# A change to a kernel

A Trainium2 kernel in raw Bass. Each change is traced through the code before it is run; then its result is given, and at the end why.

## The inputs

From the reference program:

~~~python
D_MODEL = 1024
BATCH = 1
SEQ = 512
DEPTH = 1
MLA_HEADS = 8
MLA_NOPE = 64
MLA_ROPE = 32
MLA_V = 64
MLA_QK = MLA_NOPE + MLA_ROPE
MLA_Q_RANK = 384
MLA_KV_RANK = 256
ROPE_THETA = 10000.0
NSA_HEADS = 8
NSA_KV_HEADS = 2
NSA_GROUP = NSA_HEADS // NSA_KV_HEADS
NSA_HEAD_DIM = 64
N_BRANCH = 3
CMP_BLOCK = 32
CMP_STRIDE = 16
CMP_HIDDEN = 128
SEL_BLOCK = 64
SEL_TOP_N = 16
WINDOW = 512
FORCE_SCORE = 1e4
REL_BUCKETS = 32
REL_MAX_DIST = 128
D_FF = 4 * D_MODEL
Q_BLOCK = 128
SEL_Q_BLOCK = 64
EPS = 1e-6
MLA_OUT = MLA_HEADS * MLA_V
NSA_OUT = NSA_HEADS * NSA_HEAD_DIM
MIX_WIDTH = MLA_OUT + NSA_OUT
IN_SPLIT_SIZES = (MLA_Q_RANK, MLA_KV_RANK, MLA_ROPE, NSA_HEADS * NSA_HEAD_DIM,
                  2 * N_BRANCH * NSA_KV_HEADS * NSA_HEAD_DIM, N_BRANCH * NSA_HEADS)
D_IN = sum(IN_SPLIT_SIZES)
kernel_name = "hymba_mla_nsa_hybrid_block"
_drawn_inputs = setup_inputs
def setup_inputs(seed: int = 0) -> dict:
    key = jax.random.key(seed)
    ks = jax.random.split(key, 21)
    L = DEPTH
    def nrm(k, shape, scale):
        return jax.random.normal(k, shape, jnp.float32) * scale
    def gain(k, shape):
        return 1.0 + 0.01 * jax.random.normal(k, shape, jnp.float32)
    return {
        "x": nrm(ks[0], (BATCH, SEQ, D_MODEL), 1.0),
        "ln1_g": gain(ks[1], (L, D_MODEL)),
        "w_in": nrm(ks[2], (L, D_MODEL, D_IN), D_MODEL ** -0.5),
        "mla_cq_norm_g": gain(ks[3], (L, MLA_Q_RANK)),
        "mla_ckv_norm_g": gain(ks[4], (L, MLA_KV_RANK)),
        "mla_w_uq": nrm(ks[5], (L, MLA_Q_RANK, MLA_HEADS * MLA_QK), MLA_Q_RANK ** -0.5),
        "mla_w_ukv": nrm(ks[6], (L, MLA_KV_RANK, MLA_HEADS * (MLA_NOPE + MLA_V)), MLA_KV_RANK ** -0.5),
        "mla_q_gain": gain(ks[7], (L, MLA_QK)),
        "mla_k_gain": gain(ks[8], (L, MLA_QK)),
        "nsa_q_gain": gain(ks[9], (L, NSA_HEAD_DIM)),
        "nsa_k_gain": gain(ks[10], (L, N_BRANCH, NSA_HEAD_DIM)),
        "nsa_cmp_pe": nrm(ks[11], (L, 2, CMP_BLOCK, NSA_HEAD_DIM), 0.1),
        "nsa_cmp_w1": nrm(ks[12], (L, 2, CMP_BLOCK * NSA_HEAD_DIM, CMP_HIDDEN), (CMP_BLOCK * NSA_HEAD_DIM) ** -0.5),
        "nsa_cmp_w2": nrm(ks[13], (L, 2, CMP_HIDDEN, NSA_HEAD_DIM), CMP_HIDDEN ** -0.5),
        "rel_bias": nrm(ks[14], (REL_BUCKETS, NSA_HEADS), 0.5),
        "grp_norm_mla": gain(ks[15], (L, MLA_OUT)),
        "grp_norm_nsa": gain(ks[16], (L, NSA_OUT)),
        "w_o": nrm(ks[17], (L, MIX_WIDTH, D_MODEL), MIX_WIDTH ** -0.5),
        "ln2_g": gain(ks[18], (L, D_MODEL)),
        "w_up": nrm(ks[19], (L, D_MODEL, D_FF), D_MODEL ** -0.5),
        "w_down": nrm(ks[20], (L, D_FF, D_MODEL), D_FF ** -0.5),
    }
def setup_inputs(seed=0):
    import zlib
    import numpy as np
    out = dict(_drawn_inputs(seed))
    spreads = {}
    factors = {'ln1_g': 4.749,
     'mla_cq_norm_g': 8.0,
     'mla_ckv_norm_g': 7.623,
     'mla_q_gain': 8.0,
     'mla_k_gain': 8.0,
     'nsa_q_gain': 8.0,
     'nsa_k_gain': 8.0,
     'grp_norm_mla': 8.0,
     'grp_norm_nsa': 8.0,
     'ln2_g': 7.643}
    for name, (base, spread) in spreads.items():
        noise = np.random.default_rng([zlib.crc32(name.encode()), seed]).standard_normal(out[name].shape)
        drawn = base * np.exp(spread * noise) if base else spread * noise
        out[name] = __import__('jax').numpy.asarray(drawn.astype(out[name].dtype))
    for name, factor in factors.items():
        out[name] = (out[name] * factor).astype(out[name].dtype)
    return out
~~~

## The kernel

This version passes the check below. Parts that the changes do not touch are left out, as marked.

~~~python
from contextlib import ExitStack
import concourse.bass as bass
import numpy as np
from concourse import mybir
F32 = mybir.dt.float32
F32R = mybir.dt.float32r
ALU = mybir.AluOpType
ACT = mybir.ActivationFunctionType
AX = mybir.AxisListType
P = 128
D_MODEL, SEQ, D_FF = 1024, 512, 4096
NT = SEQ // P
KD = D_MODEL // P
HEADS = 8
NOPE, ROPE, QK, VD = 64, 32, 96, 64
Q_RANK, KV_RANK = 384, 256
# ... lines 17 to 25 left out
IN_BLOCKS = {
    "cq": [(0, Q_RANK)],
    "ckv": [(Q_RANK, KV_RANK + ROPE)],
    "nq": [(Q_RANK + KV_RANK + ROPE, HEADS * HD)],
# ... lines 30 to 35 left out
def weight_pieces():
    out = []
    def add(what, count, width, split=True, first=0):
        out.extend((what, i, width, split) for i in range(first, count))
# ... lines 40 to 42 left out
    add("nq", 2, 2 * BLOCK_COLS["nq"])
    add("ukv", KV_RANK // P, HEADS * (NOPE + VD))
    add("nq", 4, 2 * BLOCK_COLS["nq"], first=2)
# ... lines 46 to 64 left out
class Signal:
    def __init__(self, nc, ctx, name, known, step=1):
        self.sem = ctx.enter_context(nc.semaphore(name))
        self.name, self.known, self.step, self.count = name, known, step, 0
    def mark(self, key=0):
        self.count += self.step
        self.known[self.name, key] = self.count
        return self.sem, self.step
    def at(self, key=0):
        return self.sem, self.known.get((self.name, key), self.step)
UNITS = [("mla", t, h) for t in range(NT) for h in range(HEADS)]
N_MLA = len(UNITS)
for _b, _t in (("sel", 3), ("win", 3), ("sel", 2), ("win", 2), ("cmp", 3), ("sel", 1), ("cmp", 2), ("win", 1), ("cmp", 1),
               ("sel", 0), ("win", 0), ("cmp", 0)):
    UNITS += [(_b, _t, h) for h in range(1 if _b == "cmp" else HEADS)]
OUTS = list(dict.fromkeys(u[0:2] for u in UNITS))
QK_ROWS = [(b, t) for b in ("uq", "ukv") for t in range(NT)]
TURN_AT = {4: QK_ROWS[-2], 8: QK_ROWS[-1]}
HEADS_AT = {1: QK_ROWS[-2], 5: QK_ROWS[-1]}
# ... lines 84 to 86 left out
WO_UNITS = [28, 28, 29, 29, 31, 31, 32, 32, 32, 33, 33, 34, 36, 37, 38, 41, 46, 47, 49, 52, 54, 56, 56, 57, 64, 68, 70, 72]
WO_AT = {}
for _n, _u in enumerate(WO_UNITS):
    WO_AT.setdefault(_u, []).append((*WO_JOBS[_n // 2], _n % 2))
LN2_AT = {3: (56, 60, 62), 2: (62, 68, 69)}
STARTED = 3
WO_LAST = {0: NT - 1, 1: 0}
WO_SPLIT = {0: 17 - N_MLA, 1: 27 - N_MLA, 2: 30 - N_MLA, 3: 20, 4: 29, 5: 38, 6: 40, 7: 42}
ROWS = [(b, t) for b in ("nkv", "cmp") for t in range(NT)]
def unit_of(row, piece_):
    return 2 + (4 * row + piece_) * 27 // 32
ROW_END = [unit_of(r, 3) for r in range(len(ROWS))]
NORM_AT = {ROW_END[0]: ("nkv", 0), ROW_END[1]: ("nkv", 1), 9: ("nq", 3), ROW_END[2]: ("nkv", 2), ROW_END[3]: ("nkv", 3),
           16: ("nq", 2), 19: ("nq", 1), 22: ("nq", 0)}
NORMS = list(NORM_AT.values())
# ... lines 102 to 108 stand in the diff
    i = SQUARE_USERS.index(key)
    return SQUARE_USERS[i - 1] if i else None
PAIR_KEYS = {ROW_END[4 + t] + 1: t for t in range(NT)}
PAIR_QUERIES = {25: 3, N_MLA + 13: 2, N_MLA + 23: 1, N_MLA + 46: 0}
DENSE = [("cq", t) for t in range(NT)] + [("ckv", t) for t in range(NT)]
DENSE += [("uq", t, c) for t in range(NT) for c in range(2)]
DENSE += [("ukv", t, c) for t in range(NT) for c in range(2)]
DENSE += [("nkv", t) for t in range(NT)] + [("cmp", t) for t in range(NT)]
DENSE += [("wo", *job) for job in WO_JOBS]
for _h in range(2):
    DENSE += [("up", _h, f) for f in range(UP_HALF)]
    DENSE += [("down", _h, c, i) for c in range(2) for i in range(UP_HALF // 2)]
def last_user(piece):
    what, i, _, _ = PIECES[piece]
    if what in ("uq", "ukv"):
        return (what, NT - 1, 1)
    if what == "wo":
        return ("wo", i // 4, WO_LAST[i // 4], i // 2 % 2)
    if what[0] == "up":
        return (*what, i)
    if what[0] == "down":
        return (*what, i)
# ... lines 131 to 135 left out
for _m, _n in enumerate(SPLITS[RING:]):
# ... lines 137 to 140 left out
    if _what == "wo":
        SPLIT_AT_UNIT.setdefault(N_MLA + WO_SPLIT[PIECES[_n][1]], []).append(_n)
    elif _g == ("wo", 0, NT - 1, 1):
        SPLIT_AT_UNIT.setdefault(N_MLA + 58, []).append(_n)
# ... lines 145 to 151 left out
def out_of(n):
    return OUTS.index(UNITS[n][0:2])
# ... lines 154 to 161 left out
def build(nc, a, out, known):
    with ExitStack() as ctx:
        base = (nc.sbuf_base + 63) // 64 * 64
        top = [base]
        def place(name, cols, dt=F32, at=None, parts=P):
            off = top[0] if at is None else at
            if at is None:
                top[0] += cols * 4
            assert off + cols * 4 <= nc.sbuf_usable_end, (name, off)
            return nc.alloc_sbuf_tensor_at(name, [parts, cols], dt, offset=off)[:, :]
# ... lines 172 to 178 left out
        w_lo = place("w_lo", RING * 1024, F32R).rearrange("p (s n) -> p s n", s=RING)
        act_hi = place("act_hi", KD * SEQ, F32R).rearrange("p (k s) -> p k s", k=KD)
        act_lo = place("act_lo", KD * SEQ, F32R).rearrange("p (k s) -> p k s", k=KD)
        r_mla = top[0]
        m_q = place("m_q", NT * HEADS * P).rearrange("p (t h s) -> p t h s", t=NT, h=HEADS)
        m_k = place("m_k", HEADS * SEQ).rearrange("p (h s) -> p h s", h=HEADS)
        m_v = place("m_v", NT * HEADS * VD).rearrange("p (t n) -> p t n", t=NT)
        n_q = place("n_q", 4 * SEQ).rearrange("p (r s) -> p r s", r=4)
        r_nk = top[0]
        n_k = place("n_k", 2 * SEQ).rearrange("p (b s) -> p b s", b=2)
        n_v = place("n_v", NT * 2 * P).rearrange("p (t b n) -> p t b n", t=NT, b=2)
        r_bias = top[0]
        bias = place("bias", HEADS * SEQ).rearrange("p (h s) -> p h s", h=HEADS)
        r_bias_c = top[0]
        bias_c = place("bias_c", NT * 2 * P).rearrange("p (t g n) -> p t g n", t=NT, g=2)
# ... lines 194 to 199 stand in the diff
        pt_far = place("pt_far", 4 * 512, at=base).rearrange("p (b n) -> p b n", b=4)
        ot_sum = place("ot_sum", P)
        raw_all = place("raw_row", 2 * 512)
        raw_row = raw_all.rearrange("p (b n) -> p b n", b=2)
        raw_cmp = raw_all.rearrange("p (t n) -> p t n", t=NT)
        square = place("square", 512)
        r_onsa = top[0]
        o_nsa = place("o_nsa", 2 * 512).rearrange("p (b n) -> p b n", b=2)
        r_mask = top[0] + 4 * CONST_AT["mask"][0]
        consts = place("consts", CONST_COLS)
        kr = place("kr", NT * ROPE).rearrange("p (t n) -> p t n", t=NT)
        gates = place("gates", NT * 24).rearrange("p (t n) -> p t n", t=NT)
        stats = place("stats", 385)
        tab_q = place("tab_q", NT * 128, at=r_onsa).rearrange("p (t n) -> p t n", t=NT)
        tab_k = place("tab_k", NT * 128, at=r_onsa + 2048).rearrange("p (t n) -> p t n", t=NT)
        ot_hi = [place(f"ot_hi{t}", 512, F32R, at=r_mla + 4096 * t).rearrange("p (c s) -> p c s", c=4) for t in range(NT)]
        ot_lo = [place(f"ot_lo{t}", 512, F32R, at=r_mla + 4096 * t + 2048).rearrange("p (c s) -> p c s", c=4) for t in range(NT)]
        gain_row = place("gain_row", D_MODEL, at=r_mla, parts=1)
        c_row = place("c_row", NT * (Q_RANK + KV_RANK), at=r_mla + 4096).rearrange("p (t n) -> p t n", t=NT)
        r_mk = r_mla + NT * HEADS * P * 4
# ... lines 220 to 228 left out
        qk_row = place("qk_row", 2 * HEADS * QK, at=base).rearrange("p (b n) -> p b n", b=2)
        qk_out = place("qk_out", HEADS * QK, at=base + 6144)
        qk_sq = place("qk_sq", HEADS * QK, at=base + 9216)
        rope_t = place("rope_t", HEADS * ROPE, at=base + 12288)
        nq_row = place("nq_row", 512, at=base + 13312)
# ... lines 234 to 243 left out
        q_pairs = {t: place(f"q_pairs{t}", HEADS * P, F32R, at=r).rearrange("p (h s) -> p h s", h=HEADS)
                   for t, r in ((3, base + 8192), (2, r_mv + 4096), (1, r_mv), (0, r_mv + 4096))}
        mix_row = place("mix_row", 2 * 512, at=r_mla).rearrange("p (b n) -> p b n", b=2)
        gate_t = place("gate_t", SEQ, at=r_bias_c, parts=24)
        z_buf = place("z_buf", 3 * 2 * 2 * N_CMP, at=r_mask).rearrange("p (a b n) -> p a b n", a=3, b=2)
        a_hi = place("a_hi", UP_HALF * SEQ, F32R, at=r_mla).rearrange("p (f s) -> p f s", f=UP_HALF)
        a_lo = place("a_lo", UP_HALF * SEQ, F32R, at=r_mla + UP_HALF * SEQ * 4).rearrange("p (f s) -> p f s", f=UP_HALF)
# ... lines 251 to 277 left out
        D, T, S, O = banks[0:2], banks[2:4], banks[4:6], banks[6:8]
# ... lines 279 to 289 left out
        dense_done, turned = signal("dense_done"), signal("turned")
        scores, mixed = signal("scores"), signal("mixed")
        pair_hi, pair_lo = signal("pair_hi"), signal("pair_lo")
        squares, copied, turn_hi = signal("squares"), signal("copied"), signal("turn_hi")
        probs, relu_done, a_hi_done = signal("probs"), signal("relu_done"), signal("a_hi_done")
        ot_copied, ot_rest, normed = signal("ot_copied"), signal("ot_rest"), signal("normed")
        act_pt, exp_small = signal("act_pt"), signal("exp_small")
        summed, scaled, turn_lo = signal("summed"), signal("scaled"), signal("turn_lo")
        lows, dve_pt, o_used = signal("lows"), signal("dve_pt"), signal("o_used")
# ... lines 299 to 305 left out
            return known.get(("bank", kind, key), 0)
        def raw_free(n):
            what, i, _, split = PIECES[n]
            if split:
                return lo_done.at(n)
            return turned.at(("hid", i // 2)) if i % 2 else taps_used.at(n)
        def used_by(n):
            what, i, _, _ = PIECES[n]
            last = {"uq": Q_RANK // P, "ukv": KV_RANK // P, "wo": 2}.get(what, 4)
            if what[0] == "up":
                return dense_done.at((*what, i))
            if what[0] == "down":
                return mixed.at((*what, NT - 1)) if i == UP_HALF // 2 - 1 else piece_used.at(n)
            if i % last < last - 1:
                return piece_used.at(n)
# ... lines 321 to 326 stand in the diff
            return pt_half[:, n % 4, :] if UNITS[n][1] < 2 else pt_far[:, n % 4, :]
        def pt_last(n):
            if n < N_MLA:
                return n - 4 if n >= 4 else None
            return n - 2 if n >= N_MLA + 2 else 2 * HEADS - 1
        def product_of(n):
            return mixed.at(n | 1 if n < N_MLA else n)
        def latent_bank(t):
            return (S + O)[t]
        def down_banks(half, c):
            return (D + T) if (half + c) % 2 == 0 else (S + O)
        def backwards(tiles):
            return tiles[:, :, ::-1]
        block = ctx.enter_context(nc.Block())
        @block.sync
        def _(sp):
# ... lines 343 to 345 left out
            for n, (what, i, width, split) in enumerate(PIECES):
# ... lines 347 to 351 left out
                if n == X_AGAIN:
                    sp.wait_ge(*scaled.at(("nq", 0)))
                    sp.wait_ge(*mixed.at(N_MLA - 1))
                    sp.wait_ge(*scores.at(UNITS.index(("win", NT - 1, HEADS - 1))))
# ... lines 356 to 368 left out
        def _(pool):
# ... lines 370 to 409 left out
            def rotate(name, t):
# ... lines 411 to 414 left out
                i = QK_ROWS.index((name, t))
                if i:
                    pool.wait_ge(*roped.at(QK_ROWS[i - 1]))
                pool.wait_ge(*scaled.at((name, t)))
# ... lines 419 to 424 left out
                pool.tensor_tensor(fin[:, :, NOPE:QK], fin[:, :, NOPE:QK], tmp, ALU.add).then_inc(*roped.mark((name, t)))
            pool.wait_ge(*dve_step.at("vec3"))
            pool.dma_start(vec_dram, bias_vec).then_inc(*vec_out.mark())
            head_rsqrt(*QK_ROWS[0])
            for i, key in enumerate(QK_ROWS[:-2]):
                head_rsqrt(*QK_ROWS[i + 1])
                rotate(*key)
            head_rsqrt(*QK_ROWS[-1])
            pool.wait_ge(*vec_out.at())
            pool.wait_ge(*dense_done.at(("ukv", NT - 1, 1)))
            pool.dma_start(bias, bass.AP(vec_dram.tensor, 0, [[1, P], [VEC, HEADS], [1, SEQ]])).then_inc(*bias_in.mark())
            def norm_rsqrt(key):
                j = NORMS.index(key) % 2
                n = 8 if key[0] == "nq" else 4
                pool.wait_ge(*summed.at(key))
# ... lines 440 to 446 stand in the diff
            def ot_rsqrt(t):
                pool.wait_ge(*dve_step.at(("ms", t)))
                pool.tensor_tensor(rs_mix[:, t:t + 1], ss_mix[:, t:t + 1], half_neg[:, 0:1], ALU.pow).then_inc(*rsqrt_done.mark(("mix", 0, t)))
            for n in range(N_MLA + 1):
                if n - 1 in HEADS_AT:
                    rotate(*HEADS_AT[n - 1])
                if n >= 1:
                    weigh(n - 1)
                if n - 2 in NORM_AT:
                    norm_rsqrt(NORM_AT[n - 2])
                if n in OT_RS:
                    ot_rsqrt(OT_RS[n])
            pool.wait_ge(*scores.at(N_MLA - 1))
            pool.memset(v_diag, 0.0)
            pool.memset(hid_v, 0.0)
# ... lines 462 to 487 left out
            for n, t in OT_RS.items():
                if n > N_MLA:
# ... lines 490 to 509 left out
        def _(act):
            act.dma_start(ident, a["consts"][:, 0:P]).then_inc(*ident_in.mark())
            def split_hi(n):
# ... lines 513 to 516 left out
                if PIECES[n][0] == "wo":
                    act.wait_ge(*consts_in.at())
                    for j, gain in enumerate(group_gains(n)):
                        ins = act.activation(w_hi[:, m % RING, 512 * j:512 * j + 512], raw[:, n % RAW, 512 * j:512 * j + 512], ACT.Copy, scale=gain)
# ... lines 521 to 592 left out
            def queries_out(t):
                act.wait_ge(*dense_done.at(("nq", t)))
                act.activation(n_q[:, :, t * P:(t + 1) * P], latent_bank(t).rearrange("p (r n) -> p r n", r=4),
                               ACT.Copy).then_inc(*copied.mark(("nq", t)))
            for i, (name, t) in enumerate(QK_ROWS):
# ... lines 598 to 603 left out
                if i >= 3:
                    for half in range(2):
                        turned_out(*QK_ROWS[i - 3], half)
                for c in range(2):
                    act.wait_ge(*dense_done.at((name, t, c)))
                    if i:
                        act.wait_ge(*summed.at(QK_ROWS[i - 1]))
                    act.activation(sq[:, 4 * c:4 * c + 4, :], src[c][:, :, 0:n], ACT.Square).then_inc(*squares.mark((name, t, c)))
                for c in range(2):
                    if i >= 2:
                        act.wait_ge(*roped.at(QK_ROWS[i - 2]))
                    if name == "ukv":
                        act.activation(m_v[:, t, 4 * c * VD:(4 * c + 4) * VD].rearrange("p (h n) -> p h n", h=4),
                                       src[c][:, :, NOPE:], ACT.Copy).then_inc(*copied.mark(("v", t, c)))
                    act.activation(row[:, 4 * c:4 * c + 4, 0:n], src[c][:, :, 0:n], ACT.Copy).then_inc(*copied.mark((name, t, c)))
                for m in ROW_SPLITS.get(i, ()):
                    split_hi(SPLITS[m])
                if i < 2:
                    latent_hi("ckv", 2 * i)
                    latent_hi("ckv", 2 * i + 1)
                if i > NT:
                    queries_out(i - NT - 1)
            for half in range(2):
                turned_out(*QK_ROWS[-3], half)
            queries_out(NT - 1)
            def exp_unit(n):
# ... lines 630 to 642 stand in the diff
                nk = 2 * P if kind == "cmp" else (t + 1) * P
                act.wait_ge(*turned.at(("p", n)))
                if pt_last(n) is not None:
                    act.wait_ge(*product_of(pt_last(n)))
                act.activation(pt_of(n)[:, 0:nk], TD[bank_of("T", ("p", n))][:, 0:nk], ACT.Copy).then_inc(*act_pt.mark(n))
            def compress_in(t):
                act.wait_ge(*dense_done.at(("cmp", t)))
                bank = D[bank_of("D", ("cmp", t))]
                act.wait_ge(*scaled.at(("nkv", NT - 2 + t // 2)))
                act.activation(raw_cmp[:, t, :], bank[:, 0:256], ACT.Copy).then_inc(*copied.mark(("raw", t)))
                act.activation(gates[:, t, :], bank[:, 256:280], ACT.Exp, scale=-1.0).then_inc(*copied.mark(("cmp", t)))
            def norm_in(key):
                b, t = key
                i = NORMS.index(key)
                if square_before(key):
                    act.wait_ge(*summed.at(square_before(key)))
                if b == "nq":
# ... lines 660 to 662 left out
                if t >= 2:
                    act.wait_ge(*scaled.at((b, t - 2)))
# ... lines 665 to 675 left out
                    act.wait_ge(*summed.at(square_before(("mix", 0, t))))
                act.activation(square, O[t % 2], ACT.Square).then_inc(*squares.mark(("mix", 0, t)))
            def pair_his(n):
                if n in PAIR_KEYS:
                    t = PAIR_KEYS[n]
                    cols = slice(t * P, (t + 1) * P)
                    act.wait_ge(*dense_done.at(("cmp", t)))
                    act.wait_ge(*dve_step.at(("turned", ("nkv", t))))
                    for g in range(2):
                        for half in range(2):
                            ins = act.activation(act_hi[64 * half:64 * half + 64, 4 + g:8:2, cols], n_k[64 * g:64 * g + 64, :, cols], ACT.Copy)
                    ins.then_inc(*pair_hi.mark(("k", t)))
                if n in PAIR_QUERIES:
                    t = PAIR_QUERIES[n]
                    dst = q_pairs[t]
                    if n >= N_MLA:
                        act.wait_ge(*(scores.at(UNITS.index(("win", 2, HEADS - 1))) if t == 0 else mixed.at(N_MLA - 1)))
                    else:
                        act.wait_ge(*turned.at((*QK_ROWS[-1], 1)))
                    act.wait_ge(*dve_step.at(("turned", ("nq", t))))
                    act.activation(dst[0:64, 0:4, :], n_q[0:64, :, t * P:(t + 1) * P], ACT.Copy)
                    act.activation(dst[0:64, 4:8, :], n_q[64:128, :, t * P:(t + 1) * P], ACT.Copy)
                    act.activation(dst[64:128, 4:8, :], n_q[64:128, :, t * P:(t + 1) * P], ACT.Copy).then_inc(*pair_hi.mark(("q", t)))
            def mla_step(n):
                if n in TURN_AT:
                    for half in range(2):
                        turned_out(*TURN_AT[n], half)
                if n - 1 in NORM_AT:
                    norm_in(NORM_AT[n - 1])
                if n - 1 in ROW_END[NT:]:
                    compress_in(ROW_END.index(n - 1) - NT)
                for m in UNIT_SPLITS.get(n, ()):
                    split_hi(SPLITS[m])
            def top_taps(t):
                act.wait_ge(*turned.at(("taps", t)))
                bank = TD[bank_of("T", ("taps", t))][:, 0:2 * P].rearrange("p (j s) -> p j s", j=2)
                for i in range(2):
                    act.activation(tap_planes[0:HD, 2 * i:2 * i + 2, t * P:(t + 1) * P], bank[HD * i:HD * i + HD, :, :],
                                   ACT.Copy).then_inc(*copied.mark(("taps", t, i)))
            def mix_square(g, t):
                i = MIXES.index((g, t))
                if i:
                    act.wait_ge(*squares.at(("mix", *MIXES[i - 1])))
                else:
                    act.wait_ge(*summed.at(SQUARE_USERS[-1]))
                act.activation(square, o_nsa[:, t % 2, :], ACT.Square, accum_out=ss_mix[:, g * NT + t:g * NT + t + 1]).then_inc(*squares.mark(("mix", g, t)))
            def ln_square(t):
                act.wait_ge(*x2_done.at((1, t, 1)))
                if t < NT - 1:
                    act.wait_ge(*squares.at(("ln2", t + 1)))
                act.activation(ln2_sq, x[:, t, :], ACT.Square, accum_out=ss_ln[:, t:t + 1]).then_inc(*squares.mark(("ln2", t)))
            def ln_his(t):
                for half in range(2):
# ... lines 729 to 735 stand in the diff
                u = n - N_MLA
                pair_his(n)
                if n < N_MLA:
                    mla_step(n)
                if n in OT_HI:
                    ot_out(OT_HI[n])
                if u in (1, 3, 5, 7):
                    top_taps(u // 2)
                if u in (15, 19):
                    kv = (u - 15) // 4
                    act.wait_ge(*dve_step.at(("z", kv)))
                    act.activation(z_buf[:, 1, kv, :], z_buf[:, 0, kv, :], ACT.Exp, scale=-1.0).then_inc(*exp_small.mark(kv))
                done = n - 5
                if done >= N_MLA and (done < last) and UNITS[done][0] == "cmp" and UNITS[done][1] > 0:
                    t = UNITS[done][1]
# ... lines 751 to 753 left out
                if done >= N_MLA and UNITS[done][0] == "cmp" and UNITS[done][1]:
                    t = UNITS[done][1]
# ... lines 756 to 786 left out
        def _(dve):
# ... lines 788 to 808 left out
            def ln1_rows(t):
                dve.wait_ge(*rsqrt_done.at(("ln1", t)))
                for half in range(2):
# ... lines 812 to 816 left out
                    dve.scalar_tensor_tensor(ln_row[:, t % 2, cols], x[:, t, cols], rs_ln[:, t:t + 1], D[half],
                                             ALU.mult, ALU.mult).then_inc(*scaled.mark(("ln1", t, half)))
            def ln2_rows(t):
# ... lines 820 to 822 left out
                dve.scalar_tensor_tensor(ln2_row[:, t % 2, :], x[:, t, :], rs_ln[:, t:t + 1], gain_ln2, ALU.mult, ALU.mult).then_inc(*scaled.mark(("ln2", t)))
# ... lines 824 to 838 left out
            def latent_row(name, t):
# ... lines 840 to 842 left out
                dve.scalar_tensor_tensor(c_row[:, t, lo:hi], c_row[:, t, lo:hi], rs_c[:, c:c + 1], gain_c[:, lo:hi],
                                         ALU.mult, ALU.mult).then_inc(*scaled.mark((name, t)))
# ... lines 845 to 882 left out
            def head_rows(name, t):
# ... lines 884 to 893 left out
                dve.tensor_tensor(row[:, :, 0:n], row[:, :, 0:n], rs.unsqueeze(2).to_broadcast([P, HEADS, n]),
                                  ALU.mult).then_inc(*scaled.mark((name, t)))
# ... lines 896 to 900 left out
                dve.wait_ge(*scaled.at((name, t)))
                dve.tensor_tensor(fin, row, tab[:, t, 0:QK].unsqueeze(1).to_broadcast([P, HEADS, QK]),
                                  ALU.mult).then_inc(*dve_step.mark(("gain", name, t)))
            head_sums(*QK_ROWS[0])
            for i, key in enumerate(QK_ROWS):
# ... lines 906 to 908 left out
                if i + 1 < len(QK_ROWS):
                    head_sums(*QK_ROWS[i + 1])
                for m in ROW_SPLITS.get(i + 1, ())[0:2]:
                    split_lo(SPLITS[m])
                if i + 2 < len(QK_ROWS):
# ... lines 914 to 916 left out
            def low_unit(n):
                kind, t, h = UNITS[n]
                b, nk = n % 2, (t + 1) * P
                bank = S[n % 2]
                dve.wait_ge(*scores.at(n))
                if n >= 2:
                    dve.wait_ge(*probs.at(n - 2))
                if kind == "cmp":
                    s = s_buf[:, b, 0:256]
# ... lines 926 to 937 left out
                other = const("mask")[:, SEQ - nk:] if kind == "mla" else bias[:, h, SEQ - nk:]
                dve.tensor_tensor_reduce(s_buf[:, b, 0:nk], bank[:, 0:nk], other, 1.0, LEAST, ALU.add, ALU.min,
                                         neg_max[:, m:m + 1]).then_inc(*lows.mark(n))
            def pt_out(n):
                kind, t, h = UNITS[n]
                nk = 2 * P if kind == "cmp" else (t + 1) * P
                dve.wait_ge(*turned.at(("p", n)))
                if pt_last(n) is not None:
                    dve.wait_ge(*product_of(pt_last(n)))
                dve.tensor_copy(pt_of(n)[:, 0:nk], TD[bank_of("T", ("p", n))][:, 0:nk]).then_inc(*dve_pt.mark(n))
            def out_row(kind, t):
# ... lines 949 to 951 left out
                n = max(i for i, u in enumerate(UNITS) if u[0] == kind and u[1] == t)
                dve.wait_ge(*probs.at(n))
# ... lines 954 to 980 left out
            def nsa_sum(key):
                j = NORMS.index(key) % 2
                n = 8 if key[0] == "nq" else 4
# ... lines 984 to 986 left out
            def nsa_row(key):
# ... lines 988 to 990 left out
                n = 8 if b == "nq" else 4
                rs = rs_row[:, 8 * j:8 * j + n]
                row = (nq_row if b == "nq" else raw_row[:, t % 2, 0:n * HD]).rearrange("p (h n) -> p h n", h=n)
                dve.wait_ge(*rsqrt_done.at(key))
                if b == "nq":
# ... lines 996 to 1004 left out
                else:
                    dve.wait_ge(*roped.at(QK_ROWS[-1]))
                if b == "nq" and t == NT - 1:
                    dve.wait_ge(*turned.at((*QK_ROWS[-1], 1)))
                fin = o_nsa[:, j, :]
                if b == "nq":
                    gain = const("g_nq").unsqueeze(1).unsqueeze(1).to_broadcast([P, 2, 4, HD])
                    dve.tensor_tensor(fin.rearrange("p (r g n) -> p g r n", r=4, g=2), row.rearrange("p (g r) n -> p g r n", g=2),
                                      gain, ALU.mult).then_inc(*scaled.mark(key))
                else:
                    gain = const("g_nk")[:, HD:3 * HD].rearrange("p (b n) -> p b n", b=2).unsqueeze(2).to_broadcast([P, 2, 2, HD])
                    dve.tensor_tensor(fin[:, 0:256].rearrange("p (b g n) -> p b g n", b=2, g=2), row.rearrange("p (b g) n -> p b g n", b=2),
                                      gain, ALU.mult).then_inc(*scaled.mark(key))
            def nsa_turned(key):
                b, t = key
                k = 4 if b == "nq" else 2
                dve.wait_ge(*turned.at(key))
                dst = (n_q if b == "nq" else n_k)[:, :, t * P:(t + 1) * P]
                src = TD[bank_of("T", key)][:, 0:k * P].rearrange("p (k s) -> p k s", k=k)
                dve.tensor_copy(dst, backwards(src) if b == "nq" else src).then_inc(*dve_step.mark(("turned", key)))
# ... lines 1025 to 1030 left out
            def pair_los(n):
# ... lines 1032 to 1041 left out
                if n - 1 in PAIR_QUERIES:
                    t = PAIR_QUERIES[n - 1]
# ... lines 1044 to 1063 left out
            def unit_den(n):
                d = UNITS[n][2] + 8 * (out_of(n) % 4)
                dve.wait_ge(*probs.at(n))
# ... lines 1067 to 1143 left out
                    if kv == 0:
                        dve.wait_ge(*pool_step.at("zeros"))
                        dve.tensor_tensor(hid_k.rearrange("p (g c) -> p g c", g=2)[:, :, 0:N_CMP], z, r, ALU.mult).then_inc(*dve_step.mark("hid_k"))
                    else:
                        dve.tensor_tensor(hid_v[:, :, 0:N_CMP], z, r, ALU.mult).then_inc(*dve_step.mark("hid_v"))
            def residual(g, t, c):
                dve.wait_ge(*dense_done.at(("wo", g, t, c)))
                xs = x[:, t, 512 * c:512 * c + 512]
                if g == 0:
                    dve.wait_ge(*x_back.at(NT - 1))
                    dve.wait_ge(*rsqrt_done.at(("mix", 0, t)))
                    dve.scalar_tensor_tensor(xs, D[bank_of("D", ("wo", g, t, c))], rs_mix[:, t:t + 1], xs,
                                             ALU.mult, ALU.add).then_inc(*x2_done.mark((g, t, c)))
                    return
                dve.wait_ge(*x2_done.at((0, t, c)))
# ... lines 1159 to 1165 stand in the diff
                if n < last:
                    low_unit(n)
                compress(n - N_MLA)
                pair_los(n)
                if n < N_MLA:
                    mla_step(n)
                if n >= 1 and n - 1 < N_MLA:
                    unit_den(n - 1)
                if n in OT_LO:
                    ot_low(OT_LO[n])
                if n in OT_MS:
                    ot_mean(OT_MS[n])
                if n - 1 >= N_MLA and n - 1 < last and UNITS[n - 1][0] == "cmp":
                    t, m = UNITS[n - 1][1], out_of(n - 1)
                    dve.wait_ge(*probs.at(n - 1))
                    dve.tensor_reduce(den[:, 8 * (m % 4):8 * (m % 4) + 8], p_buf[:, (n - 1) % 2, 0:256].rearrange("p (h c) -> p h c", h=HEADS),
                                      AX.X, ALU.add).then_inc(*dve_step.mark(("den", t)))
                done = n - 5
                if done >= N_MLA and done < last:
                    kind, t, h = UNITS[done]
# ... lines 1186 to 1189 left out
                for g, t, c, j in WO_AT.get(n - N_MLA, ()):
# ... lines 1191 to 1193 left out
                if done >= N_MLA and done < last and UNITS[done][0] == "cmp":
                    mix_lows(1, UNITS[done][1])
                for t in (3, 2):
                    if n - N_MLA == LN2_AT[t][1]:
                        dve.wait_ge(*gain2_in.at())
                        ln2_rows(t)
                    if n - N_MLA == LN2_AT[t][2]:
# ... lines 1201 to 1233 left out
        def _(pe):
# ... lines 1235 to 1256 left out
            def turn(key, tiles, freed_by, kind="T", step=P):
                bank = take(kind, key, freed_by)
                if kind == "D":
                    known["bank", "T", key] = 2 + known["bank", "D", key]
                for i, tile in enumerate(tiles):
                    k, m = tile.shape
                    ins = pe.transpose(bank[0:m, i * step:i * step + k], tile, ident[0:k, 0:k])
                ins.then_inc(*turned.mark(key))
            def turn_ln(name, t, kind="T"):
                rows_ = ln_row if name == "ln1" else ln2_row
                for half in range(2):
                    if name == "ln1":
                        pe.wait_ge(*scaled.at((name, t, half)))
                    elif half == 0:
                        pe.wait_ge(*scaled.at((name, t)))
                    turn((name, t, half), [rows_[:, t % 2, (4 * half + k) * P:(4 * half + k + 1) * P] for k in range(4)],
# ... lines 1273 to 1301 left out
            def turn_heads(name, t):
                pe.wait_ge(*roped.at((name, t)))
                for half in range(2):
                    turn((name, t, half), [qk_out[:, (4 * half + h) * QK:(4 * half + h + 1) * QK] for h in range(4)],
# ... lines 1306 to 1321 left out
            def turn_latent(name, t):
                lo, n = (0, 3) if name == "cq" else (Q_RANK, 2)
                pe.wait_ge(*scaled.at((name, t)))
                turn((name, t), [c_row[:, t, lo + k * P:lo + (k + 1) * P] for k in range(n)], (turn_lo, (name, t)))
# ... lines 1326 to 1334 left out
            for half in range(2):
                bank = take("D", ("gain", half), (scaled, ("ln1", NT - 1, half)))
# ... lines 1337 to 1363 left out
            def query_part(i, t):
                if i == 0:
                    pe.wait_ge(*copied.at(("ckv", t)))
                h, l = piece("nq", i)
# ... lines 1368 to 1371 left out
                if i == 3:
                    ins.then_inc(*dense_done.mark(("nq", t)))
                elif t == NT - 1:
                    used(ins, "nq", i)
            for i in range(len(QK_ROWS)):
                for c in range(2):
                    expand(*QK_ROWS[i], c)
# ... lines 1379 to 1383 left out
                if i >= 2:
                    turn_heads(*QK_ROWS[i - 2])
# ... lines 1386 to 1397 left out
            def score_unit(n):
                kind, t, h = UNITS[n]
                nk = (t + 1) * P
                bank = S[n % 2]
                if n >= 2:
                    pe.wait_ge(*(dve_step.at(("c0", UNITS[n - 2][1])) if UNITS[n - 2][0] == "cmp" else lows.at(n - 2)))
                if n - 2 - N_MLA in TAIL_READ:
                    pe.wait_ge(*dve_step.at(TAIL_READ[n - 2 - N_MLA]))
                compress_tail(n - N_MLA)
                if n < 2:
                    pe.wait_ge(*copied.at(("nq", n)))
                if kind == "mla":
                    if h % 4 == 0:
                        pe.wait_ge(*copied.at(("turned", ("ukv", t, h // 4))))
                    ins = pe.matmul(bank[:, 0:nk], m_q[0:QK, t, h, :], m_k[0:QK, h, 0:nk], start=True, stop=True)
                elif kind == "cmp":
                    by_row = bank[:, 0:2 * P].rearrange("p (g r c) -> p r g c", g=2, r=4)
                    for r in range(4):
                        ins = pe.matmul(by_row[:, r], n_q[:, r, t * P:(t + 1) * P], k_cmp, start=True, stop=True)
                else:
                    if kind == "sel" and h == 0:
                        pe.wait_ge(*pair_lo.at(("q", t)))
                        pe.wait_ge(*pair_lo.at(("k", t)))
                    at = 4 + 2 * int(kind == "win") + h // 4
                    pe.matmul(bank[:, 0:nk], q_pairs[t][:, h, :], act_hi[:, at, 0:nk], start=True, stop=False)
                    ins = pe.matmul(bank[:, 0:nk], q_pairs[t][:, h, :], act_lo[:, at, 0:nk], start=False, stop=True)
                ins.then_inc(*scores.mark(n))
            def turn_unit(n):
# ... lines 1426 to 1432 stand in the diff
                bank = O[m % 2]
                pe.wait_ge(*(act_pt if n % 2 == 0 else dve_pt).at(n))
                if h == 0 or kind == "cmp":
                    k2, t2 = OUTS[m - 2]
                    pe.wait_ge(*(dve_step.at(("ms", t2)) if k2 == "mla" else o_used.at((k2, t2)) if k2 == "sel" else dve_step.at(("o", k2, t2))))
                if kind == "cmp":
                    for g in range(2):
                        ins = pe.matmul(bank[:, 256 * g:256 * g + 256], pt_of(n)[:, g * P:(g + 1) * P], v_diag[:, g, :], start=True, stop=True)
                else:
                    for j in range(t + 1):
                        v = n_v[:, j, int(kind == "win"), HD * (h // 4):HD * (h // 4) + HD]
                        ins = pe.matmul(bank[:, 64 * h:64 * h + 64], pt_of(n)[:, j * P:(j + 1) * P], v, start=j == 0, stop=j == t)
                ins.then_inc(*mixed.mark(n))
            def mix_pair(n):
                _, t, h = UNITS[n]
                pe.wait_ge(*act_pt.at(n))
                pe.wait_ge(*dve_pt.at(n + 1))
                if h == 0:
                    pe.wait_ge(*(copied.at(("nq", 2 + t)) if t < 2 else dve_step.at(("ms", t - 2))))
                for j in range(t + 1):
                    for i in range(2):
                        ins = pe.matmul(O[t % 2][64 * i:64 * i + 64, P * (h // 2):P * (h // 2) + P], m_v[:, j, (h + i) * VD:(h + i + 1) * VD],
                                        pt_of(n + i)[:, j * P:(j + 1) * P], start=j == 0, stop=j == t)
                ins.then_inc(*mixed.mark(n + 1))
# ... lines 1457 to 1459 left out
            def turn_nsa(key):
                b, t = key
                pe.wait_ge(*scaled.at(key))
                turn(key, [o_nsa[:, NORMS.index(key) % 2, k * P:(k + 1) * P] for k in range(4 if b == "nq" else 2)], (dve_step, ("turned", key)))
            def turn_taps(t):
                turn(("taps", t), [raw_cmp[:, t, j * P:(j + 1) * P] for j in range(2)], (dve_step, ("taps", t, 1)), kind="D")
# ... lines 1466 to 1481 left out
            def turn_mix(g, t):
                pe.wait_ge(*(mixed_last.at() if (g, t) == (1, 0) else mix_done.at((g, t))))
                turn(("mix", g, t), [mix_row[:, MIXES.index((g, t)) % 2, k * P:(k + 1) * P] for k in range(4)],
                     (turn_lo, ("mix", g, t)), kind="D")
            def compress(u):
# ... lines 1487 to 1490 left out
                if u == 3:
                    pe.wait_ge(*dve_step.at(("g1", NT - 1)))
                    turn("gt", [gates[:, t, :] for t in range(NT)], (dve_step, "gt"), kind="D")
                if u == 5:
                    pe.wait_ge(*dve_step.at("gt"))
                    turn("gates", [gate_t[:, t * P:(t + 1) * P] for t in range(NT)], (dve_step, "gates"), kind="D", step=24)
                if u in (7, 8):
                    g = u - 7
                    pe.wait_ge(*biasc_in.at(HEADS - 1))
                    turn(("bc", g), [bias_ct[:, g, t * P:(t + 1) * P] for t in reversed(range(NT))], (dve_step, ("bc", g)), kind="D")
# ... lines 1501 to 1528 left out
                    pe.matmul(dst, h[:, ws], act_lo[:, k, cols], start=False, stop=False)
                    ins = pe.matmul(dst, l[:, ws], act_hi[:, k, cols], start=False, stop=k == KD - 1)
                return ins
            last = len(UNITS)
            for n in range(last + 10):
                if n == N_MLA:
                    pe.wait_ge(*dve_step.at(("turned", NORMS[-1])))
                if n < last:
                    if UNITS[n] == ("cmp", NT - 1, 0):
                        pe.wait_ge(*dve_step.at("k_cmp"))
                    score_unit(n)
                if n < N_MLA:
                    for r, key in enumerate(ROWS):
                        here = [i for i in range(4) if unit_of(r, i) == n]
                        if here:
                            project(*key, here)
# ... lines 1545 to 1555 stand in the diff
                if n in OT_SUM:
                    ot_squares(OT_SUM[n])
                if n - 9 >= N_MLA and n - 9 < last and UNITS[n - 9][0] == "cmp":
                    turn_mix(1, UNITS[n - 9][1])
                for job in WO_AT.get(n - N_MLA, ()):
                    project_out(*job)
                for t in (3, 2):
                    if n - N_MLA == LN2_AT[t][2]:
                        turn_ln("ln2", t, kind="D")
                if n == last + 6:
                    pe.wait_ge(*turn_lo.at(("ln2", 2, 1)))
                    up(0, 0, slice(2 * P, SEQ))
            turn_ln("ln2", 1)
            for c in range(2):
                for j in range(2):
# ... lines 1571 to 1625 left out
    return np.eye(P, dtype=np.float32), mask, rope.reshape(P, -1), onehot
# ... lines 1627 to 1673 left out
~~~

## The check

Each version is built for the chip and then run in the instruction-level simulator with its race detector on. The run must end, and the outputs must be finite and agree with the reference within bounds. A version can fail by a data race, a semaphore race, a deadlock, NaN or inf, wrong values, a read of memory that it has not written, or a refusal by the build. The simulator fills memory that was never written with NaN and refuses most reads of bytes that still belong to an earlier tile.

## Change 1, to the kernel above

~~~diff
--- before.py
+++ after.py
@@ -102,7 +102,7 @@
 NQ_BLOCKS = {0: [(0, 0), (0, 1)], 1: [(0, 2), (0, 3)], 2: [(1, 0)], 3: [(1, 1), (1, 2), (1, 3)]}
 for _t in range(NT):
     NQ_BLOCKS[4 + _t] = [(2, _t), (3, _t)]
-OT_HI, OT_LO, OT_SUM, OT_MS, OT_RS = ({HEADS * t + HEADS + d: t for t in range(NT)} for d in (4, 5, 7, 8, 9))
+OT_HI, OT_LO, OT_SUM, OT_MS, OT_RS = ({HEADS * t + HEADS + d: t for t in range(NT)} for d in (5, 6, 8, 9, 10))
 SQUARE_USERS = sorted([(n + 1, 0, key) for n, key in NORM_AT.items()] + [(n, 1, ("mix", 0, t)) for n, t in OT_HI.items()])
 SQUARE_USERS = [key for _, _, key in SQUARE_USERS]
 def square_before(key):
@@ -194,6 +194,7 @@
         r_work = top[0]
         s_buf = place("s_buf", 2 * 512).rearrange("p (b n) -> p b n", b=2)
         p_buf = place("p_buf", 2 * 512).rearrange("p (b n) -> p b n", b=2)
+        p_far = place("p_far", 2 * 512, at=r_mla + 12288).rearrange("p (b n) -> p b n", b=2)
         pt_all = place("pt_buf", 2 * 512)
         pt_buf = pt_all.rearrange("p (b n) -> p b n", b=2)
         pt_half = pt_all.rearrange("p (b n) -> p b n", b=4)
@@ -321,6 +322,12 @@
             return dense_done.at(last_user(n))
         def up_bank(half, f):
             return ((S + O) if half == 0 else (D + T))[f % 4]
+        def p_of(n):
+            if n < N_MLA and n % 4 >= 2:
+                return p_far[:, n % 4 - 2, :]
+            return p_buf[:, n % 2, :]
+        def p_last(n):
+            return n - 4 if n < N_MLA + 2 else n - 2
         def pt_of(n):
             if n >= N_MLA:
                 return pt_buf[:, n % 2, :]
@@ -440,7 +447,7 @@
                 rsqrt(key, rs_row[:, 8 * j:8 * j + n], ss_row[:, 8 * j:8 * j + n], HD)
             def weigh(n):
                 kind, t, h = UNITS[n]
-                p = p_buf[:, n % 2, 0:(t + 1) * P]
+                p = p_of(n)[:, 0:(t + 1) * P]
                 d = h + 8 * (out_of(n) % 4)
                 pool.wait_ge(*dve_step.at(("rden", n)))
                 pool.tensor_scalar(p, p, rden[:, d:d + 1], 1.0, ALU.mult, ALU.mult).then_inc(*normed.mark(n))
@@ -630,13 +637,13 @@
                 kind, t, h = UNITS[n]
                 nk = 2 * P if kind == "cmp" else (t + 1) * P
                 act.wait_ge(*lows.at(n))
-                if n >= 2:
-                    act.wait_ge(*turned.at(("p", n - 2)))
+                if p_last(n) >= 0:
+                    act.wait_ge(*turned.at(("p", p_last(n))))
                 if kind == "cmp":
-                    act.activation(p_buf[:, n % 2, 0:nk], s_buf[:, n % 2, 0:nk], ACT.Exp, scale=-1.0).then_inc(*probs.mark(n))
+                    act.activation(p_of(n)[:, 0:nk], s_buf[:, n % 2, 0:nk], ACT.Exp, scale=-1.0).then_inc(*probs.mark(n))
                 else:
                     m, d = (h + 8 * out_of(n)) % 16, h + 8 * (out_of(n) % 4)
-                    act.activation(p_buf[:, n % 2, 0:nk], s_buf[:, n % 2, 0:nk], ACT.Exp, scale=-1.0,
+                    act.activation(p_of(n)[:, 0:nk], s_buf[:, n % 2, 0:nk], ACT.Exp, scale=-1.0,
                                    bias=neg_max[:, m:m + 1], accum_out=den[:, d:d + 1]).then_inc(*probs.mark(n))
             def pt_out(n):
                 kind, t, h = UNITS[n]
@@ -729,7 +736,9 @@
                     to_hi(("ln2", t, half), act_hi[:, 4 * half:4 * half + 4, t * P:(t + 1) * P], 4, P)
             last = len(UNITS)
             for n in range(last + 6):
-                if n - 3 >= 0 and n - 3 < last and (n - 3) % 2 == 0:
+                if n - 4 >= 0 and n - 4 < N_MLA and (n - 4) % 2 == 0:
+                    pt_out(n - 4)
+                if n - 3 >= N_MLA and n - 3 < last and (n - 3) % 2 == 0:
                     pt_out(n - 3)
                 if n - 1 >= 0 and n - 1 < last:
                     exp_unit(n - 1)
@@ -1159,7 +1168,9 @@
                 dve.tensor_tensor(xs, D[bank_of("D", ("wo", g, t, c))], xs, ALU.add).then_inc(*x2_done.mark((g, t, c)))
             last = len(UNITS)
             for n in range(last + 9):
-                if n - 3 >= 0 and n - 3 < last and (n - 3) % 2 == 1:
+                if n - 4 >= 0 and n - 4 < N_MLA and (n - 4) % 2 == 1:
+                    pt_out(n - 4)
+                if n - 3 >= N_MLA and n - 3 < last and (n - 3) % 2 == 1:
                     pt_out(n - 3)
                 if n == N_MLA:
                     dve.wait_ge(*bias_in.at())
@@ -1426,7 +1437,7 @@
                 kind, t, h = UNITS[n]
                 pe.wait_ge(*(normed if kind == "mla" else probs).at(n))
                 count = 2 if kind == "cmp" else t + 1
-                turn(("p", n), [p_buf[:, n % 2, j * P:(j + 1) * P] for j in range(count)], (act_pt if n % 2 == 0 else dve_pt, n))
+                turn(("p", n), [p_of(n)[:, j * P:(j + 1) * P] for j in range(count)], (act_pt if n % 2 == 0 else dve_pt, n))
             def mix_unit(n):
                 kind, t, h = UNITS[n]
                 m = out_of(n)
@@ -1545,11 +1556,13 @@
                 if n in TURN_AT:
                     turn_heads(*TURN_AT[n])
                 compress(n - N_MLA)
-                if n - 4 >= 0 and n - 4 < N_MLA and (n - 4) % 2:
-                    mix_pair(n - 5)
+                if n - 5 >= 0 and n - 5 < N_MLA and (n - 5) % 2:
+                    mix_pair(n - 6)
                 if n - 4 >= N_MLA and n - 4 < last:
                     mix_unit(n - 4)
-                if n - 2 >= 0 and n - 2 < last:
+                if n - 3 >= 0 and n - 3 < N_MLA:
+                    turn_unit(n - 3)
+                if n - 2 >= N_MLA and n - 2 < last:
                     turn_unit(n - 2)
                 if n - 4 in NORM_AT:
                     turn_nsa(NORM_AT[n - 4])
~~~

### Trace

1. The diff, in order.
   - `OT_HI, OT_LO, OT_SUM, OT_MS, OT_RS`: offsets d go from (4, 5, 7, 8, 9) to (5, 6, 8, 9, 10). The keys shift by one unit.
   - `p_far`: new alias of 2*512 fp32 at `r_mla + 12288`; SBUF does not grow.
   - `p_of`, `p_last`: MLA probabilities rotate over four slots, and the later kinds keep two.
   - `weigh` (Pool), `exp_unit` (ACT) and `turn_unit` (PE) use `p_of(n)`. `exp_unit` waits on `turned.at(("p", p_last(n)))`.
   - `pt_out` on ACT and DVE: for MLA it moves from trip n+3 to trip n+4.
   - PE loop: `mix_pair` moves one trip later, and the MLA `turn_unit` moves from lag 2 to lag 3.

2. The slots. For n < 32, n%4 = 0, 1 gives `p_buf[0]`, `p_buf[1]`, and n%4 = 2, 3 gives `p_far[0]`, `p_far[1]`. Does `p_last` name the previous holder each time? For n = 6 it is 2 (`p_far[0]`), and for n = 31 it is 27 (`p_far[1]`). For n = 32 and 33, `n < N_MLA + 2` gives 28 and 29, the last users of `p_buf[0]` and `p_buf[1]`, since 30 and 31 sit in `p_far`. For n = 34 it is 32. For n = 0 to 3 the value is negative and the wait is skipped. The rotation itself is sound.

3. The seam at N_MLA. PE trip 33 turns unit 30; trip 34 turns 31 and then 32; trip 35 turns 33. ACT runs `pt_out(30)` on trip 34, and DVE runs `pt_out(31)` on trip 35. ACT trip 35 runs `pt_out(32)`. Does the T bank taken for unit 32 need something later than itself? The copy of unit 30 on ACT trip 34 frees a bank, and it needs only the turn of 30 on PE trip 33. No cycle shows here.

4. The mixes. The first is PE n = 6, where (6-5)%2 = 1 gives `mix_pair(0)`; it waits on `act_pt.at(0)` from ACT trip 4 and `dve_pt.at(1)` from DVE trip 5. The last is n = 36, `mix_pair(30)`, followed in the same trip by `mix_unit(32)`. Tile t ends with `mix_pair(8t+6)` on trip 8t+12, and `OT_HI` now falls on 8t+13, so the shift fits the later mix. `OT_RS` for t = 3 is 42, above N_MLA, and is served by `for n, t in OT_RS.items(): if n > N_MLA`. Bank `O[0]` for unit 16 waits on `("ms", 0)`, which DVE gives on trip 17, while the mix is on trip 22. This closes.

5. `SQUARE_USERS`. `OT_HI` keys are 13, 21, 29, 37. The normal rows use keys plus one: 5, 8, 10, 12, 15, 17, 20, 23. ACT issues `mla_step` before `ot_out`, and the sort follows the same order, so the chain of `square` waits on earlier users only.

6. What lies under `p_far`? `m_q` is placed first at `r_mla` with NT*HEADS*P = 4096 columns, or 16384 bytes, viewed as `p (t h s)`. One tile t takes 8*128*4 = 4096 bytes, so t = 3 covers `r_mla + 12288` to `r_mla + 16384`. `p_far` covers 2*512*4 = 4096 bytes from `r_mla + 12288`. The two coincide exactly. `p_far[0]` is heads 0 to 3 of `m_q[:, 3]`, and `p_far[1]` is heads 4 to 7.

7. Is `m_q[:, 3]` dead while `p_far` is in use? `UNITS = [("mla", t, h) for t in range(NT) for h in range(HEADS)]` runs t upward, so tile 3 is units 24 to 31. `score_unit` reads `m_q[0:QK, t, h, :]`, so it reads these bytes on PE trips 24 to 31.

8. When are those queries written? The body of `turned_out` is left out. The printed loop calls `turned_out(*QK_ROWS[i - 3], half)`; row ("uq", 3) has index 3 and is handled at i = 6, before the unit loop. `TURN_AT` leaves only ("ukv", 2) and ("ukv", 3) for units 4 and 8. No printed line turns "uq" tile 3 again after unit 2, so the queries stand there from before unit 0 and must last until unit 31.

9. First overwrite. `exp_unit(2)` on ACT writes `p_of(2)[:, 0:nk]` with nk = 128, which is the head 0 queries of tile 3. Unit 22 has t = 2, nk = 384, and writes heads 0 to 2. Every slot use from n = 2 therefore destroys queries that units 24 and later multiply with `m_k`. Those scores would be products of probabilities, finite but wrong.

10. Are the overwrite and the read at least ordered? Candidate pair: `exp_unit(22)` writing `p_far[0]` columns 0 to 383, and `score_unit(24)` reading `m_q[0:QK, 3, 0, :]`, which is columns 0 to 127 of the same bytes.
    - ACT: `act.wait_ge(*lows.at(22))`, then `turned.at(("p", 18))`, then the write, which marks `probs` 22.
    - PE: `pe.wait_ge(*lows.at(n - 2))` with n = 24 is `lows.at(22)`. With h = 0 it also waits `copied.at(("turned", ("ukv", 3, 0)))`, marked around ACT trip 8.

    Both sides start from the same `lows` increment. PE does not wait on `probs` 22 there, and ACT does not wait on `scores` 24.

11. Could earlier PE waits imply `probs` 22? PE trip 23 turns unit 20, which waits `normed.at(20)`. PE trip 24 turns unit 21, but after the score. The turn of unit 22 is on trip 25, also after it. `lows` 22 is marked by DVE before `unit_den(22)`, which is on DVE trip 23. `project` and some bank waits are left out, but no printed wait reaches `probs` 22. The Trainium skill's architecture page says engines run in parallel and synchronise only through semaphores, so ACT and PE have no other order.

12. A second pair confirms it. `weigh(22)` on Pool rewrites `p_far[0]` in place after `dve_step.at(("rden", 22))`. PE scores 24 without a wait on `normed` 22, so a Pool write and the PE read are unordered too. Earlier slot users are ordered by PE's own turns: unit 18 was turned on trip 21, before score 24.

13. Other aliases at that place. `c_row` spans `r_mla + 4096` to `r_mla + 14336`, and its reads belong to the latent phase before the units. `ot_hi[3]` and `ot_lo[3]` start at `r_mla + 12288` and are written from unit 37 on. The last `p_far` reader, `turn_unit(31)`, is on PE trip 34, and the later mixes depend on it. Neither adds a fault.

14. Weighing. The rotation, lags and seam hold. The placement does not, because `p_far` sits on the live tile 3 queries. Wrong queries follow on any schedule. Around unit 24, the race detector meets the ACT write of unit 22 and the PE read of `m_q[:, 3, 0, :]`, which nothing printed orders. The forecast is a data race, with wrong queries behind it.

Verdict before the run: it fails with a data race (chance of passing: 4 in 100).

### Result

The version failed with a data race.

~~~text
RaceCondition: Single-core race (core 0)
READ(m_q_55) without proper synchronization with prior op WRITE(p_far_65) which is Activation instruction #196, but this READ is only synchronized with Activation instructions through #195.
Prior Instruction I-1110 : ACT Activation wait:S[turned]>=61 out=[dt.float32@p_far_65_set:[[1024, 128], [1, 384]], dt.float32@stats_75_set+98:[[385, 128], [1, 1]]] in=[dt.float32@s_buf_63_set:[[1024, 128], [1, 384]], dt.float32@stats_75_set+66:[[385, 128], [1, 1]], -1, 0] func=ActivationFunctionType.Exp  update:S[probs]++1
Current Instruction I-4689 :  PE Matmult wait:S[copied]>=57 out=[dt.float32@bank4_set:[[512, 128], [1, 512]]] in=[dt.float32@m_k_56_set:[[4096, 96], [1, 512]], dt.float32@m_q_55_set+3072:[[4096, 96], [1, 128]]] start_tensor_calc=True stop_tensor_calc=True tile_size=(128, 128) tile_position=(0, 0)  update:S[scores]++1
~~~

## Trying a fix

Steps 6, 7 and 10 found this: I-1110 is `exp_unit(22)` writing 384 columns of `p_far_65`, and I-4689 is `score_unit(24)` reading `m_q_55` from column 3072, live tile 3 queries. A wait would keep wrong queries, so `p_far` needs dead bytes. The 4096 bytes at `r_bias_c` match its size.

~~~diff
--- before.py
+++ after.py
@@ -195,5 +195,5 @@
         s_buf = place("s_buf", 2 * 512).rearrange("p (b n) -> p b n", b=2)
         p_buf = place("p_buf", 2 * 512).rearrange("p (b n) -> p b n", b=2)
-        p_far = place("p_far", 2 * 512, at=r_mla + 12288).rearrange("p (b n) -> p b n", b=2)
+        p_far = place("p_far", 2 * 512, at=r_bias_c).rearrange("p (b n) -> p b n", b=2)
         pt_all = place("pt_buf", 2 * 512)
         pt_buf = pt_all.rearrange("p (b n) -> p b n", b=2)
~~~

`p_far` now covers exactly `bias_c` and leaves `m_q` whole, with no growth of SBUF. The turns that lead to `gate_t` and `bias_c` start on PE trip 35, after unit 31 is turned on trip 34. Earlier users of those bytes likely end before the first scores. A left-out alias at `r_bias_c`, or a slot or bank fault beyond unit 24, is the remaining risk; the repair more likely passes than not. Chance of passing: 79 in 100.

The patched version passed the check.

The run confirms that with `p_far` at `r_bias_c` the whole change passes; it does not confirm a chip run, since the patched version was not run on one. The patch cures the fault: `m_q` stays whole, no wait is added, and the four slots and the later lags are kept. That earlier users of the `bias_c` bytes end in time was a guess at left-out lines.

## Why change 1 failed

Accesses by different engines to the same bytes, at least one of them a write, need waits that order them, directly or through other engines; the rule is the message's. Before the change nothing printed in the unit loop wrote over tile 3 of `m_q` before its last score: the probabilities had `p_buf` alone, and the next printed users of those bytes, `ot_hi[3]` and `ot_lo[3]`, came after unit 31.

A chip would be harmed too: by the code, units 2, 6, 10, 14 and 18 overwrite the head 0 queries of tile 3 before unit 24 reads them, whatever the timing (not run).

The trace in hindsight. The forecast was right. Steps 6 to 8, 10 and 11 decided it.

Step 9 is false in "Every slot use from n = 2": units 30 and 31 write only after `lows` 30 and 31, when heads 0 to 3 and then all eight have been scored, so they destroy no query still to be read. Two smaller slips change nothing: in step 3 the copy of unit 30 needs more than its turn, since `pt_out(30)` also waits on `mixed` 27, from PE trip 32; and in step 13 `ot_lo[3]` starts at `r_mla + 14336`, not 12288.

The result settles the doubt of step 11 about left-out bank waits: none covered the write. The pass of the patched version bears out steps 2 to 5 on rotation, lags and seam. Step 12's Pool pair and step 9's wrong values were not seen in a run of their own.

To carry over. When a buffer is placed over an older one by address, compute which slice of the old tensor lies there and find that slice's last reader, then look for an order from that reader to the first new write, by a wait or a chain of waits when they are on different engines.
